# A change to a kernel

A Trainium2 kernel in raw Bass. Each change is traced through the code before it is run; then its result is given, and at the end why.

## The inputs

From the reference program:

~~~python
D_MODEL = 1024
BATCH = 1
SEQ = 512
DEPTH = 1
N_META = 16
BLOCK = 128
PAD = BLOCK - N_META
WINDOW = 128
A_HEADS = 8
A_KV_HEADS = 2
A_HEAD_DIM = 64
B_HEADS = 8
B_HEAD_DIM = 64
B_Q_RANK = 256
B_KV_RANK = 128
IDX_HEADS = 4
IDX_DIM = 64
TOPK_MAX = 256
N_BUCKETS = 32
MAX_DISTANCE = 128
TOTAL_HEADS = A_HEADS + B_HEADS
D_FF = -(-8 * D_MODEL // (3 * 256)) * 256
EPS = 1e-6
NEG = -1e30
IN_WIDTHS = (A_HEADS * A_HEAD_DIM, A_KV_HEADS * A_HEAD_DIM, A_KV_HEADS * A_HEAD_DIM,
             B_Q_RANK, B_KV_RANK, IDX_HEADS * IDX_DIM, IDX_DIM, IDX_HEADS, 2 * D_MODEL)
IN_SPLITS = tuple(sum(IN_WIDTHS[:i + 1]) for i in range(len(IN_WIDTHS) - 1))
D_IN = sum(IN_WIDTHS)
HEAD_DIM = 64
A_HEADS_2 = D_MODEL // 256
A_V_DIM = 2 * HEAD_DIM
A_WIDTH = A_HEADS_2 * A_V_DIM
B_HEADS_2 = D_MODEL // 128
B_KV_HEADS = max(1, B_HEADS_2 // 4)
B_GROUP = B_HEADS_2 // B_KV_HEADS
B_WIDTH = B_HEADS_2 * HEAD_DIM
D_FF_2 = -(-8 * D_MODEL // (3 * 256)) * 256
VA_W = A_WIDTH
def setup_inputs(seed=0):
    out = dict(first_inputs(seed))
    for name, value in second_inputs(seed + 1).items():
        if name != "x":
            out[name + "_2"] = value
    return out
def setup_inputs(seed=0):
    import zlib
    import numpy as np
    out = dict(_drawn_inputs(seed))
    spreads = {}
    factors = {'b_gates': 8.0,
     'q_norm_g': 8.0,
     'kv_norm_g': 4.826,
     'idx_k_ln_g': 3.27,
     'idx_k_ln_b': 5.704,
     'sinks': 8.0,
     'norm_mix_2': 3.536,
     'lambda_q1_2': 8.0,
     'lambda_k1_2': 3.091,
     'subln_gain_2': 6.679,
     'sink_logits_2': 64.0,
     'norm_ffn_2': 4.061,
     'norm_final_2': 8.052,
     'lambda_q2_2': 8.0,
     'lambda_k2_2': 8.0}
    for name, (base, spread) in spreads.items():
        noise = np.random.default_rng([zlib.crc32(name.encode()), seed]).standard_normal(out[name].shape)
        drawn = base * np.exp(spread * noise) if base else spread * noise
        out[name] = jnp.asarray(drawn.astype(out[name].dtype))
    for name, factor in factors.items():
        out[name] = (out[name] * factor).astype(out[name].dtype)
    return out
~~~

## The kernel

This version passes the check below. Parts that the changes do not touch are left out, as marked.

~~~python
from contextlib import ExitStack
import numpy as np
import concourse.bass as bass
from concourse import mybir
F32 = mybir.dt.float32
F32R = mybir.dt.float32r
BF16 = mybir.dt.bfloat16
I32 = mybir.dt.int32
ACT = mybir.ActivationFunctionType
ALU = mybir.AluOpType
AX_X = mybir.AxisListType.X
P = 128
D = 1024
KD = D // P
SEQ = 512
HT = SEQ // 2
NB = SEQ // P
META = 16
NKEY = META + SEQ
MC = NB
FF = 2816
FPARTS = (8, 8, 6)
assert sum(FPARTS) * P == FF
NFH = max(FPARTS)
HD = 64
# ... lines 26 to 41 left out
HN_ROW = 576
# ... lines 43 to 60 left out
def feed_forward(l):
    return [f for ab, n in zip("abc", FPARTS) for f in ((f"gu{l}{ab}", 2 * n, KD, 1), (f"dn{l}{ab}", KD, n, 1))]
GATE_PLAIN = (4, 0, 0)
assert all((n - m) % 2 == 0 for n, m in zip(FPARTS, GATE_PLAIN))
def gate_pairs_before(l, part):
    counts = [(n - m) // 2 for n, m in zip(FPARTS, GATE_PLAIN)]
    return (l - 1) * sum(counts) + sum(counts[:part])
# ... lines 68 to 73 stand in the diff
          ("gates1", 2 * KD, KD, 1), ("br1", 2 * KD, 4, 1), ("out1", KD, KD, 1),
          *feed_forward(1),
# ... lines 76 to 79 left out
PAIRS = {n: s // 2 for n, s, _, _ in PHASES}
LOADS = {n: d for n, _, _, d in PHASES}
PAIR0, LOAD0, AFTER = {}, {}, {}
_pairs = _loads = 0
for _i, (_n, _s, _kc, _d) in enumerate(PHASES):
    PAIR0[_n], LOAD0[_n] = _pairs, _loads
# ... lines 86 to 88 left out
POOL_LOW = ("iq1", "aq1", "uq1", "gates1", "qa2", "qb2", "gates2")
ROWS = [("attn_norm_g", KD), ("ffn_norm_g", KD), ("final_norm_g", KD), ("norm_mix_2", KD), ("norm_ffn_2", KD),
        ("norm_final_2", KD), ("b_gates", 2 * KD), ("q_norm_g", 2), ("subln_gain_2", 1)]
ROW = {}
# ... lines 93 to 100 left out
        self.eng, self.sem, self.n, self.off = eng, sem, 0, 0
    def link(self, ins):
        ins.then_inc(self.sem, 1)
        self.n += 1
        self.eng.wait_ge(self.sem, self.off + self.n)
# ... lines 106 to 168 left out
def build(nc, t, out):
    with ExitStack() as ctx:
        def sem(name):
            return ctx.enter_context(nc.semaphore(name))
# ... lines 173 to 175 left out
        def at(name, shape, offset, dt=F32):
            n = int(np.prod(shape[1:])) * size[dt]
            assert offset + n <= nc.sbuf_usable_end, (name, offset + n - nc.sbuf_usable_end)
            return nc.alloc_sbuf_tensor_at(name, shape, dt, offset=offset), -(-(offset + n) // 32) * 32
# ... lines 180 to 183 left out
        stage = keep("stage", [P, 2, NFH * P])
# ... lines 185 to 187 left out
        R = Rk[:, META:NKEY]
# ... lines 189 to 215 left out
        lam, mask = lam_mask[:, 0:4], lam_mask[:, 4:5]
# ... lines 217 to 230 left out
        hn = hn_rows[:, :, :, HN_ROW - NKEY:]
        oA, o = at("oA", [P, 2, 4, SEQ], hn0, F32R)
        oB, _ = at("oB", [P, 2, 4, SEQ], o, F32R)
# ... lines 234 to 243 left out
        squares, _ = at("squares", [P, D], ar0)
# ... lines 245 to 256 left out
        vB, _ = at("vB", [P, NB, NH * HD], o1)
# ... lines 258 to 269 left out
        on, o4 = at("on", [P, NB, SEQ], o2)
# ... lines 271 to 276 left out
        selm, _ = at("selm", [P, NB, NKEY], o, BF16)
        diag, _ = at("diag", [P, NB, P], o)
        diag_r, o6 = at("diag_r", [P, 2, NB, P], o, F32R)
        sq, o6 = at("sq", [P, SEQ], o6)
        sqacc, _ = at("sqacc", [P, 2, SEQ], tail)
# ... lines 282 to 290 left out
        yw, _ = at("yw", [P, NB, SEQ], o)
# ... lines 292 to 304 left out
        yn, _ = at("yn", [P, NB, SEQ], tail)
# ... lines 306 to 309 left out
        mix32, _ = at("mix32", [P, 3, SEQ], o)
        hid, o = at("hid", [P, 2, NFH, SEQ], ar0, F32R)
        ft, o = at("ft", [P, 5, SEQ], o)
        part_z, o = at("part_z", [P, SEQ], o)
        sums0 = o
        wsum, o = at("wsum", [P, 4 * SEQ], sums0)
# ... lines 316 to 319 left out
        ta, o = at("ta", [P, KD // 2, HT], o)
        tb, o = at("tb", [P, KD // 2, HT], o)
        assert o <= tail
# ... lines 323 to 328 stand in the diff
        yout, _ = at("yout", [P, NB, D], gate0)
        psL = ctx.enter_context(nc.psum_tensor("psL", [P, 2, 512], F32))
        psS = ctx.enter_context(nc.psum_tensor("psS", [P, 4, 512], F32))
        def x_bank(k):
            return (psL[:, k % 2, :], psS[:, 2 + k % 2, :])[k // 2 % 2]
# ... lines 334 to 337 left out
        def kz_banks(c):
            return psT if c % 2 else psL
        def vB_bank(c):
            return (psL[:, 0, :], psL[:, 1, :], psT[:, 0, :], psT[:, 1, :], psL[:, 0, :])[c]
        psT = ctx.enter_context(nc.psum_tensor("psT", [P, 2, 512], F32))
        def fin_bank(n, half):
# ... lines 344 to 349 stand in the diff
        fB_row = nc.dram_tensor("bias_row_B", [NH, LEN_B], F32).ap()
        fA_dram = nc.dram_tensor("bias_by_distance_A", [P, NH, LEN_A + 1], F32).ap()
        fB_dram = nc.dram_tensor("bias_by_distance_B", [P, NH, LEN_B + 1], F32).ap()
        w_in = [sem(f"w_in{b}") for b in range(2)]
        hi = [sem(f"hi{b}") for b in range(2)]
        lo = [sem(f"lo{b}") for b in range(2)]
        mm = [sem(f"mm{b}") for b in range(2)]
        ev = [sem(f"ev{b}") for b in range(2)]
        x_in = [sem(f"x_in{q}") for q in range(4)]
        dve_own = sem("dve_own")
        pool_own = sem("pool_own")
        meta_in, g1_in, rows_in, tab_in, vec_in, wuk_in, lam_in, lam_sum = [
            sem(n) for n in "meta_in g1_in rows_in tab_in vec_in wuk_in lam_in lam_sum".split()]
        consts, zeros, gvec_t, gvec_ok, x_t, x_high, xT_act, xT_dve, xlo, x_sq, meta_t, metaT_ok, mhi, mlo = [
            sem(n) for n in "consts zeros gvec_t gvec_ok x_t x_high xT_act xT_dve xlo x_sq meta_t metaT_ok mhi mlo".split()]
        f_mm, fA_ok, f_row, f_out, biasA_in, biasB_in = [sem(n) for n in "f_mm fA_ok f_row f_out biasA_in biasB_in".split()]
        diag_ok, bcast, R_ok, ssq_in, ssq_mm = [
            sem(n) for n in "diag_ok bcast R_ok ssq_in ssq_mm".split()]
        nat_t, nat_taken, nat_ok, key_t, key_taken, bqhi, bqlo = [
            sem(n) for n in "nat_t nat_taken nat_ok key_t key_taken bqhi bqlo".split()]
        kz_mm, kz_even, kz_odd, vB_mm, vB_a, vB_d, cm8_ok, biasM_ok, vm8_ok = [
            sem(n) for n in "kz_mm kz_even kz_odd vB_mm vB_a vB_d cm8_ok biasM_ok vm8_ok".split()]
        lg_mm, lg_taken, lg_used = [sem(n) for n in "lg_mm lg_taken lg_used".split()]
# ... lines 373 to 391 stand in the diff
        block = ctx.enter_context(nc.Block())
        def by_rows(w, k0=0, kc=None):
            v = w.rearrange("(k p) n -> p k n", p=P)
            return v if kc is None else v[:, k0:k0 + kc, :]
        win1, win2 = by_rows(t["w_in"][0]), by_rows(t["w_in_2"][0])
        @block.sync
        def _(sp):
            def load(name, i, b, src, col, piece=0, width=P):
                kc = KC[name]
                slot = stage[:, b, 0:kc * P].rearrange("p (k n) -> p k n", k=kc)
                if piece == 0 and not (name == "kv1" and isinstance(i, int) and i == 0):
                    sp.wait_ge(lo[b], PAIR0[name] + i)
                sp.dma_start(slot[:, :, piece:piece + width], src[:, :, bass.ds(col, width)]).then_inc(w_in[b], 16)
# ... lines 405 to 432 left out
            def layer_rest(l, win, gates_at, wa, wb, wo, wg, wu, wd):
# ... lines 434 to 443 left out
                with sp.Fori(0, PAIRS[f"out{l}"]) as i:
                    for b in range(2):
                        load(f"out{l}", i, b, by_rows(wo), i * (2 * P) + b * P)
                for part, ab in enumerate("abc"):
                    f0 = sum(FPARTS[:part])
# ... lines 449 to 460 stand in the diff
            layer_rest(1, win1, GATES1_COL, t["w_branch_a"][0], t["w_branch_b"][0], t["w_out"][0],
                       t["w_ffn_gate"][0], t["w_ffn_up"][0], t["w_ffn_down"][0])
            with sp.Fori(0, PAIRS["kv2"] - 1) as i:
                for b in range(2):
                    load("kv2", i, b, win2, i * (2 * P) + (512 + b * P))
# ... lines 466 to 485 left out
        def _(pool):
            own = Tally(pool, pool_own)
# ... lines 488 to 516 left out
            def low(name, i, b):
                pool.wait_ge(hi[b], PAIR0[name] + i + 1)
                n = KC[name] * P
                pool.tensor_tensor(wl[:, b, 0:n], stage[:, b, 0:n], wh[:, b, 0:n].bitcast(F32), ALU.subtract).then_inc(lo[b], 1)
# ... lines 521 to 553 left out
            def mask_bias(j):
                i, h, K, _ = la_units[j]
                pool.wait_ge(sel_ok, i + 1)
                if j >= 4:
                    pool.wait_ge(ph["la"]["neg"], j - 3)
                pool.tensor_tensor(biasM[:, j % 4, 0:K], biasB[:, h, NKEY - K:NKEY], selm[:, i, 0:K], ALU.subtract).then_inc(biasM_ok, 1)
            la_units = list(latent_units())
            for b in range(2):
                pool.wait_ge(mm[b], PAIR0["br1"])
# ... lines 563 to 568 stand in the diff
                      allow_small_or_imprecise_dtypes=True).then_inc(dist_ok, 1)
            def bias_unit(j):
                i, h = divmod(j, 4)
                if i >= 2:
                    pool.wait_ge(ph["df"]["neg"], 8 * (i - 1))
                pool.tensor_scalar(biasD[i % 2][:, h, META:NKEY], dist[:, 3 * P - P * i:3 * P - P * i + SEQ],
                                   -(2.0 ** (-8.0 * (h + 1) / 4)), None, ALU.mult).then_inc(biasD_ok, 1)
            def stack_maps_meta(u):
                i, h = divmod(u, 4)
                pool.wait_ge(df_sum, u + 1)
                if h == 0 and i >= 2:
                    pool.wait_ge(ph["df"]["pt"], META_TURN[4][i - 2] + 1)
                pool.tensor_copy(m8d[:, i % 2, h * META:(h + 1) * META], W6[:, u % 3, 0, 0:META]).then_inc(ph["df"]["meta"], 1)
# ... lines 582 to 610 left out
            pool.wait_ge(dist_ok, 3)
            pool.memset(biasW[:, :, 0:META], 0.0)
            pool.memset(biasW[:, :, META + WIN2:], 0.0)
            for u in range(2, 16):
# ... lines 615 to 617 left out
                elif u < 4:
                    bias_window(2 * u - 4, 2 * u - 2)
# ... lines 620 to 625 stand in the diff
            act.dma_start(rows[0:KD, :], t["attn_norm_g"].rearrange("a (k p) -> (a k) p", p=P)).then_inc(g1_in, 16)
            act.dma_start(metain[:, 0, :], t["meta_tokens"]).then_inc(meta_in, 16)
            act.dma_start(metain[:, 1, :], t["meta_tokens_2"]).then_inc(meta_in, 16)
            def high(name, i, b):
                act.wait_ge(w_in[b], 16 * (LOAD0[name] + LOADS[name]) + i * (16 * LOADS[name]))
                if not (name == "kv1" and isinstance(i, int) and i == 0):
                    act.wait_ge(mm[b], PAIR0[name] + i)
                n = KC[name] * P
                act.activation(wh[:, b, 0:n], stage[:, b, 0:n], ACT.Copy).then_inc(hi[b], 1)
            def high_next(name, i, last):
                if not last:
                    high(name, i + 1, 0)
                elif AFTER[name]:
                    high(AFTER[name], 0, 0)
# ... lines 640 to 681 left out
            high("kv1", 1, 0)
            act.wait_ge(bcast, 1)
            act.activation(R, psT[:, 1, :], ACT.Copy).then_inc(R_ok, 1)
# ... lines 685 to 691 stand in the diff
            for k in range(2):
                g = ROW["q_norm_g"] + k
                act.activation(bqg[:, 0, k, :], bqT[:, k, :], ACT.Copy, scale=gvec[:, g:g + 1]).then_inc(bqhi, 1)
            for i in range(2):
                high("aq1", 0, i)
# ... lines 697 to 700 left out
            act.activation(cT[:, 0:META], psT[:, 0, 0:META], ACT.Copy).then_inc(key_taken, 1)
            def relu_of(u0, u1):
                for u in range(u0, u1):
                    K = META + P * (u // 4 + 1)
# ... lines 705 to 743 left out
            def mask_block(i):
                K = META + P * (i + 1)
# ... lines 746 to 802 left out
            def branches(l):
                name, m0 = f"br{l}", (l - 1) * KD
                def pair(i, last):
# ... lines 806 to 819 left out
            def squares_and_gain(name, norm, grow):
                def chunk(i, b):
                    act.wait_ge(ev[b], PAIR0[name] + i + 1)
                    act.wait_ge(h_sq2, 2 * i + (squares_cleared(norm) + b))
                    act.activation(hn[:, 0, bass.ds(2 * i + b, 1), META:], hT[:, bass.ds(2 * i + b, 1), :], ACT.Copy,
                                   scale=gvec[:, bass.ds(2 * i + (grow + b), 1)]).then_inc(hg_hi, 1)
                    act.activation(sq[:], hT[:, bass.ds(2 * i + b, 1), :], ACT.Square).then_inc(h_sq, 1)
                    act.activation(hg[:, bass.ds(2 * i + b, 1), :], hT[:, bass.ds(2 * i + b, 1), :], ACT.Copy,
                                   scale=gvec[:, bass.ds(2 * i + (grow + b), 1)]).then_inc(hg_ok, 1)
                def pair(i, last):
                    high(name, i, 1)
                    chunk(i, 0)
                    high_next(name, i, last)
                    chunk(i, 1)
# ... lines 834 to 843 stand in the diff
                act.wait_ge(w_in[1], 16 * (LOAD0[name] + LOADS[name]) + i * (16 * LOADS[name]))
                act.wait_ge(mm[1], PAIR0[name] + i)
                act.activation(wh[:, 1, SEQ:2 * SEQ], stage[:, 1, SEQ:2 * SEQ], ACT.Copy).then_inc(hi[1], 1)
# ... lines 847 to 857 stand in the diff
                    high_next(name, 0, False)
                for i in range(plain):
                    if i:
                        high_next(name, i, False)
                    act.wait_ge(ev[0], PAIR0[name] + i + 1)
                    act.activation(ft[:, 1, :], ft[:, 0, :], ACT.Tanh, scale=0.5).then_inc(t_ok, 1)
# ... lines 864 to 866 left out
                        token_sum_high(l, 3)
# ... lines 868 to 909 stand in the diff
            only_high("dn1a")
# ... lines 911 to 914 left out
            def chunk1(i, b):
                act.wait_ge(ev[b], PAIR0[name] + i + 1)
                act.wait_ge(h_sq2, 2 * i + (squares_cleared(1) + b))
                n = bass.ds(2 * i + b, 1)
                act.activation(hn[:, 0, n, META:], hT[:, n, :], ACT.Copy, scale=g12[:, n]).then_inc(hg_hi, 1)
                act.activation(tmp[:, 0, :], hT[:, n, :], ACT.Square)
                act.activation(tmp[:, 1, :], hT[:, n, :], ACT.Square,
                               scale=gvec[:, bass.ds(2 * i + (ROW["final_norm_g"] + b), 1)]).then_inc(h_sq, 1)
# ... lines 923 to 975 left out
            def chunk2(i, b):
# ... lines 977 to 979 left out
                act.activation(hgf[:, bass.ds(2 * i + b, 1), :], hT[:, bass.ds(2 * i + b, 1), :], ACT.Copy,
                               scale=gvec[:, bass.ds(2 * i + (ROW["norm_final_2"] + b), 1)]).then_inc(fin_gain, 1)
# ... lines 982 to 1020 left out
        def _(v):
# ... lines 1022 to 1024 left out
            def low(name, i, b, by_pool=POOL_LOW):
                if name in by_pool:
                    return
                v.wait_ge(hi[b], PAIR0[name] + i + 1)
                n = KC[name] * P
                v.tensor_tensor(wl[:, b, 0:n], stage[:, b, 0:n], wh[:, b, 0:n].bitcast(F32), ALU.subtract).then_inc(lo[b], 1)
            def low_next(name, i, last):
                if not last:
                    low(name, i + 1, 0)
                elif AFTER[name]:
                    low(AFTER[name], 0, 0)
            def done(name, i, b):
                v.wait_ge(mm[b], PAIR0[name] + i + 1)
# ... lines 1038 to 1169 left out
            low("iq1", 0, 0, ())
            take_scaled("bq1", 0, 1, bqT[:, 1, :], R)
            low("iq1", 0, 1, ())
            v.wait_ge(ev[0], PAIR0["bq1"] + 1)
            v.wait_ge(ev[1], PAIR0["bq1"] + 1)
# ... lines 1175 to 1181 stand in the diff
            v.wait_ge(nat_t, 1)
            for n, dst in enumerate((cn, ikn, avn)):
                dv.link(v.tensor_copy(dst[:, 0:NB, :], psS[:, n, :].rearrange("p (c f) -> p c f", c=NB)))
                ins = v.tensor_copy(dst[0:META, MC, :], psT[0:META, 0, n * P:(n + 1) * P])
# ... lines 1186 to 1233 left out
            def add_logits(u0, u1):
                for u in range(u0, u1):
                    i, h = divmod(u, 4)
                    K = META + P * (i + 1)
# ... lines 1238 to 1271 left out
            def top_rounds(j):
                for i, n in SELECTION[j]:
                    K = META + P * (i + 1)
# ... lines 1275 to 1286 left out
                v.tensor_tensor(st[:, 2, :], sinkb[:, l, :], negm[:, i * NH:(i + 1) * NH], ALU.add).then_inc(p["es"], 1)
# ... lines 1288 to 1306 left out
            for j in range(len(units) + 4):
                for u in (j, j + 1) if j < len(units) and j % 2 == 0 else ():
                    i, h, _, W, _ = units[u]
# ... lines 1310 to 1340 left out
                v.tensor_copy(dst[:, i % 2, h * META:(h + 1) * META], cols).then_inc(p["meta"], 1)
            units = list(latent_units())
            p = ph["la"]
            for t in range(len(units) // 2 + 4):
                for u in (2 * t, 2 * t + 1) if 2 * t < len(units) else ():
                    i, h, K, _ = units[u]
# ... lines 1347 to 1368 left out
            def branches(l):
                name, m0 = f"br{l}", (l - 1) * KD
                def pair(i, last):
# ... lines 1372 to 1405 left out
            def out_project(l, norm, hg0, grow):
# ... lines 1407 to 1414 left out
                def pair(i, last):
# ... lines 1416 to 1425 left out
            def token_sum(l, n):
# ... lines 1427 to 1429 left out
                out_, a, b = ((ta, hg[:, lower, HT:], hg[:, lower, 0:HT]), (tb, hg[:, upper, HT:], ta[:]),
                              (ta, hg[:, upper, 0:HT], tb[:]), (tb, hg[:, upper, HT:], hg[:, lower, HT:]))[n]
                v.tensor_tensor(out_[:], a, b, ALU.subtract).then_inc(xt_sum, 1)
                v.wait_ge(xt_sum, 4 * (l - 1) + n + 1)
            def token_sum_low(l, n):
                v.wait_ge(xt_hi, 4 * (l - 1) + n + 1)
# ... lines 1436 to 1456 stand in the diff
                v.wait_ge(hi[1], PAIR0[name] + i + 1)
                v.tensor_tensor(wl[:, 1, SEQ:2 * SEQ], stage[:, 1, SEQ:2 * SEQ], wh[:, 1, SEQ:2 * SEQ].bitcast(F32), ALU.subtract).then_inc(lo[1], 1)
            def opened(i, f0, gated, tanh):
                v.wait_ge(t_ok, f0 + i + 1)
                dv.link(v.scalar_tensor_tensor(out=gated, in0=tanh, scalar=1.0, in1=gated, op0=ALU.add, op1=ALU.mult))
            def times_up(name, i, b, up, f0, gated, between=None):
                done(name, up, b)
                v.tensor_tensor(ft[:, 3, :], psL[:, b, :], R, ALU.mult).then_inc(ev[b], 1)
                if between:
# ... lines 1466 to 1477 stand in the diff
                        new_rms(head[0])
                        diagonals_split(diag_r, rs[:, 0:4]).then_inc(diag_ok, 1)
                        token_sum(l, 0)
                        v.wait_ge(bcast, head[1])
                        v.tensor_copy(R, psT[:, 1, :]).then_inc(R_ok, 1)
# ... lines 1483 to 1491 left out
                    v.tensor_tensor(ft[:, 0, :], psL[:, 0, :], R, ALU.mult).then_inc(ev[0], 1)
                    if i:
                        low_next(name, i, False)
                    opened(i, f0, ft[:, 0, :], ft[:, 1, :])
                    if i == 1:
                        token_sum_low(l, 0)
                        token_sum(l, 2)
                    elif i == 2:
# ... lines 1500 to 1566 stand in the diff
            swiglu(1, 0, (2, 3))
            down(1, 0)
# ... lines 1569 to 1686 left out
            for j in range(len(units) + 6):
                for u in (j, j + 1) if j < len(units) and j % 2 == 0 else ():
                    i, h, _, n, _, _, b, _ = units[u]
                    W = n + META
# ... lines 1691 to 1711 left out
                    v.tensor_tensor(y16, y16, spread(rs[:], P), ALU.mult).then_inc(ph["df"]["es"], 1)
# ... lines 1713 to 1764 left out
        def _(pe):
            def product(name, i, b, x, meta=0, made=None, between={}):
                pe.wait_ge(lo[b], PAIR0[name] + i + 1)
                if not (name == "kv1" and isinstance(i, int) and i == 0):
                    pe.wait_ge(ev[b], PAIR0[name] + i)
                kc = KC[name]
                parts = [(psL[:, b, :], META, NKEY)] if x is hn else [(psL[:, b, :], 0, SEQ)]
                if meta:
                    half = NKEY // 2
                    parts = [(psS[:, 2 * b + 1, 0:half], half, NKEY), (psS[:, 2 * b, 0:half], 0, half)]
                for m, (dst, c0, c1) in enumerate(parts):
                    if m and meta > 1:
                        pe.wait_ge(mlo, meta - 1)
                    for k in range(kc):
                        if (m, k) in between:
                            between[m, k]()
                        if made and m == 0:
                            pe.wait_ge(made[0], made[1] + k + 1)
                        for n, (w, part) in enumerate(((wh, 0), (wh, 1), (wl, 0))):
                            ins = pe.matmul(dst, w[:, b, k * P:(k + 1) * P], x[:, part, k, c0:c1], start=k + n == 0, stop=k == kc - 1 and n == 2)
                ins.then_inc(mm[b], 1)
            def products(name, x, first=0, meta=0, made=None):
# ... lines 1787 to 1794 left out
                else:
                    for i in range(first, PAIRS[name]):
                        for b in range(2):
                            product(name, i, b, x, meta=meta)
            def half_product(dst, weights, c0, x, add=False):
                whi, wlo = weights
                for k in range(KD // 2):
                    cols = slice(c0 + k * P, c0 + (k + 1) * P)
# ... lines 1803 to 1835 stand in the diff
                return ins
            def spread_split(bank, d):
                for part in range(2):
                    ins = pe.matmul(psT[:, bank, :], ones_r[:], d[:, part].rearrange("p n c -> p (n c)"), start=part == 0, stop=part == 1)
# ... lines 1840 to 1936 left out
            def logits(t):
                def unit():
# ... lines 1939 to 1943 left out
                    K = META + P * (i + 1)
# ... lines 1945 to 1998 left out
            for j in range(len(units) + 3):
                if j < len(units) and j % 2 == 0:
                    if j:
                        pe.wait_ge(p["neg"], j)
                    for u in (j, j + 1):
                        i, h, k0, W, _ = units[u]
# ... lines 2005 to 2055 left out
            def latent_scores(t):
                u0 = 2 * t
                i, h, K, _ = units[u0]
# ... lines 2059 to 2115 left out
            def layer_rest(l, ssq0, norm):
# ... lines 2117 to 2133 left out
                product(name, 0, 0, hn, made=(hg_lo, KD * (2 * l - 2)), between={(0, 5): norm_sums})
                product(name, 0, 1, hn, between={(0, 4): norm_spread})
                for i in range(1, GATE_PLAIN[0]):
# ... lines 2137 to 2144 stand in the diff
            def sums_of_both():
                pe.wait_ge(h_sq2, squares_cleared(1) + KD)
# ... lines 2147 to 2219 left out
            for j in range(len(units) + 4):
# ... lines 2221 to 2224 left out
                for u in (j, j + 1) if j < len(units) and j % 2 == 0 else ():
                    i, h, lo_c, W, wcol, mcol, _, _ = units[u]
# ... lines 2227 to 2336 left out
~~~

## The check

Each version is built for the chip and then run in the instruction-level simulator with its race detector on. The run must end, and the outputs must be finite and agree with the reference within bounds. A version can fail by a data race, a semaphore race, a deadlock, NaN or inf, wrong values, a read of memory that it has not written, or a refusal by the build. The simulator fills memory that was never written with NaN and refuses most reads of bytes that still belong to an earlier tile. The race detector takes semaphore waits and drains, with what follows from them, as order. Queue order serves between TensorE's matmuls and transposes, except in the row-tile case below; on another engine it does not order a compute instruction's write after an earlier compute instruction's read, whatever the distance. It also counts as data races, when nothing orders them, two engines on one PSUM bank and 32-partition quadrant, reads included; two matmuls from different row tiles of one tiling mode into one bank and quadrant; and two Pool instructions in which different Q7 cores both read or both write the same 16 partitions, the cores being counted from each operand's start partition. A wait on an engine's compute instruction covers its earlier compute instructions. Most reads of SBUF or PSUM bytes last written under another tensor's name are refused, padding included.

## Change 1, to the kernel above

~~~diff
--- before.py
+++ after.py
@@ -68,6 +68,8 @@
 def gate_pairs(l, part):
     first = gate_pairs_before(l, part)
     return [(p, first + (p - GATE_PLAIN[part]) // 2) for p in range(GATE_PLAIN[part], FPARTS[part], 2)]
+def pair_list(l, part):
+    return [e for i, n in gate_pairs(l, part) for e in ((i, 2 * n, False), (i + 1, 2 * n + 1, True))]
 def before_part(l, part):
     return (l - 1) * sum(FPARTS) + sum(FPARTS[:part])
 PHASES = [("kv1", 4, KD, 1), ("bq1", 2, KD, 1), ("iq1", 2, KD, 1), ("aq1", 4, KD, 2), ("uq1", 4, 2, 1),
@@ -323,6 +325,7 @@
         tanh2, o = at("tanh2", [P, SEQ], tail + 2 * SEQ * 4)
         part_x, o = at("part_x", [P, SEQ], o)
         assert o <= tail + 4 * SEQ * 4
+        inner2, _ = at("inner2", [P, SEQ], o)
         xt, o = at("xt", [P, 2, 4, KD // 2, HT], gate0, F32R)
         assert o <= hn0
         hgf, _ = at("hgf", [P, KD, SEQ], hn0)
@@ -344,6 +347,8 @@
             return ((psS[:, 2, :], psS[:, 3, :]), (psL[:, 0, :], psL[:, 1, :]), (psS[:, 0, :], psS[:, 1, :]), (psT[:, 0, :], psS[:, 2, :]))[n][half]
         def heads_bank(m, i):
             return psT[:, i, :] if m == 3 and i < 2 else psS[:, i - 2, :] if m == 3 else psS[:, i, :]
+        def pair_banks(up):
+            return (psL[:, 1, 0:HT], psL[:, 0, 0:HT], psT[:, 0, 0:HT], psT[:, 1, 0:HT]) if up else [psS[:, n, 0:HT] for n in range(4)]
         def last_bank(half, b):
             return (psS if half else psL)[:, b, 0:HT]
         fA_row = nc.dram_tensor("bias_row_A", [NH, LEN_A], F32).ap()
@@ -373,19 +378,20 @@
         sel_ok, top_ok = sem("sel_ok"), sem("top_ok")
         th_ok = [sem(f"th_ok{b}") for b in range(2)]
         ph = {}
-        for n in ("w1", "la", "df", "w2"):
-            ph[n] = {k: sem(f"{n}_{k}") for k in "s neg p pt ptx pv meta es on".split()}
+        for n, unused in (("w1", "meta"), ("la", "es"), ("df", ""), ("w2", "")):
+            ph[n] = {k: sem(f"{n}_{k}") for k in "s neg p pt ptx pv meta es on".split() if k != unused}
         oT_mm, o_hi, o_lo = [sem(n) for n in "oT_mm o_hi o_lo".split()]
         mix_ok, mix_hi, mix_lo, t_ok, hid_ok, hid_hi, hid_lo = [
             sem(n) for n in "mix_ok mix_hi mix_lo t_ok hid_ok hid_hi hid_lo".split()]
         h_sq, h_sq2, hg_hi, hg_lo = [sem(n) for n in "h_sq h_sq2 hg_hi hg_lo".split()]
-        biasD_ok, biasW_ok, dist_ok, df_sum, y_sq, lam_e = [
-            sem(n) for n in "biasD_ok biasW_ok dist_ok df_sum y_sq lam_e".split()]
+        biasD_ok, biasW_ok, dist_ok, df_sum, y_sq = [
+            sem(n) for n in "biasD_ok biasW_ok dist_ok df_sum y_sq".split()]
         recip_ok, kbm_ok = sem("recip_ok"), sem("kbm_ok")
         gate_rest_in, rest_hi = sem("gate_rest_in"), sem("rest_hi")
         hg_ok, xt_sum, xt_hi, xt_lo = [sem(n) for n in "hg_ok xt_sum xt_hi xt_lo".split()]
         ws_sum, ws_hi, ws_lo = [sem(n) for n in "ws_sum ws_hi ws_lo".split()]
         acc_x, acc_y, out_x, out_y, out_z, gate_ok = [sem(n) for n in "acc_x acc_y out_x out_y out_z gate_ok".split()]
+        upper_ok, open_ok, gated_ok = [sem(n) for n in "upper_ok open_ok gated_ok".split()]
         fin_gain, fin_rms, fin_out = sem("fin_gain"), sem("fin_rms"), sem("fin_out")
         last_mm, last_add, last_sq, last_sum_ok = sem("last_mm"), sem("last_add"), sem("last_sq"), sem("last_sum_ok")
         fin_t, fin_ok = [sem("fin_t0"), sem("fin_t1")], [sem("fin_ok0"), sem("fin_ok1")]
@@ -449,12 +455,12 @@
                     for i in range(GATE_PLAIN[part]):
                         load(f"gu{l}{ab}", i, 0, by_rows(wg), (f0 + i) * P)
                         load(f"gu{l}{ab}", i, 1, by_rows(wu), (f0 + i) * P)
-                    for i, n in gate_pairs(l, part):
+                    for i, q, up in pair_list(l, part):
+                        if q:
+                            sp.wait_ge(ws_sum, 2 * q)
                         for b in range(2):
-                            load(f"gu{l}{ab}", i, b, by_rows(wg), (f0 + i + b) * P)
-                        sp.wait_ge(ws_sum, 2 * n + 2)
-                        for b in range(2):
-                            load(f"gu{l}{ab}", i + 1, b, by_rows(wu), (f0 + i + b) * P)
+                            load(f"gu{l}{ab}", i, b, by_rows(wu if up else wg), (f0 + i - up + b) * P)
+                    sp.wait_ge(ws_sum, 2 * q + 2)
                     with sp.Fori(0, PAIRS[f"dn{l}{ab}"]) as i:
                         for b in range(2):
                             load(f"dn{l}{ab}", i, b, by_rows(wd, f0, FPARTS[part]), i * (2 * P) + b * P)
@@ -563,6 +569,41 @@
             pool.wait_ge(biasB_in, 4 * 16)
             for j in range(len(la_units)):
                 mask_bias(j)
+            def weight_sums(name, i, q, half):
+                a11, a12 = stage[:, 0, 0:SEQ], stage[:, 0, SEQ:2 * SEQ]
+                a21, a22 = stage[:, 1, 0:SEQ], stage[:, 1, SEQ:2 * SEQ]
+                s1, s2, s4, s3 = [wsum[:, n * SEQ:(n + 1) * SEQ] for n in range(4)]
+                if half == 0:
+                    for b in range(2):
+                        pool.wait_ge(w_in[b], 16 * (LOAD0[name] + LOADS[name] + i * LOADS[name]))
+                if q:
+                    pool.wait_ge(ws_lo, 2 * (q - 1) + half + 1)
+                if half == 0:
+                    own.link(pool.tensor_tensor(s1, a21, a22, ALU.add))
+                    pool.tensor_tensor(s2, s1, a11, ALU.subtract).then_inc(ws_sum, 1)
+                else:
+                    pool.wait_ge(ws_sum, 2 * q + 1)
+                    pool.tensor_tensor(s3, a11, a21, ALU.subtract)
+                    pool.tensor_tensor(s4, a12, s2, ALU.subtract).then_inc(ws_sum, 1)
+            def gate_rms(n):
+                for m in range(2):
+                    pool.wait_ge(open_ok, 2 * n + m + 1)
+                    pool.tensor_tensor(ft[:, 2 * m, :], ft[:, 2 * m, :], R, ALU.mult).then_inc(gated_ok, 1)
+            def feed_sums(l):
+                pool.wait_ge(xt_sum, 4 * l)
+                for part, ab in enumerate("abc"):
+                    name, entries = f"gu{l}{ab}", pair_list(l, part)
+                    for half in range(2):
+                        weight_sums(name, *entries[0][0:2], half)
+                    for e, (i, q, up) in enumerate(entries):
+                        nxt = entries[e + 1][0:2] if e + 1 < len(entries) else None
+                        if nxt:
+                            weight_sums(name, *nxt, 0)
+                        if up:
+                            gate_rms(q // 2)
+                        if nxt:
+                            weight_sums(name, *nxt, 1)
+            feed_sums(1)
             pool.wait_ge(ev[1], PAIR0["kv2"] + 1)
             pool.memset(m8d[:, :, 4 * META:], 0.0).then_inc(zeros, 1)
             pool.iota(dist[:], pattern=[[-1, DIST]], base=3 * P, channel_multiplier=1,
@@ -620,6 +661,7 @@
                 else:
                     bias_window(u - 8, u - 7)
             lows("gates2")
+            feed_sums(2)
         @block.scalar
         def _(act):
             act.preload_act_table(ACT.Exp)
@@ -685,7 +727,7 @@
             high("kv1", 1, 1)
             high_next("kv1", 1, True)
             act.wait_ge(lam_sum, 1)
-            act.activation(lam[:, 2:4], lam[:, 0:2], ACT.Exp).then_inc(lam_e, 1)
+            act.activation(lam[:, 2:4], lam[:, 0:2], ACT.Exp).then_inc(lam_sum, 1)
             only_high("bq1")
             high("iq1", 0, 1)
             act.wait_ge(ssq_in, 1)
@@ -834,10 +876,10 @@
                 with act.Fori(0, PAIRS[name] - 1) as i:
                     pair(i, False)
                 pair(PAIRS[name] - 1, True)
-            def sum_high(pair, half):
-                act.wait_ge(ws_sum, 2 * pair + half + 1)
-                if pair:
-                    act.wait_ge(acc_x, 3 * pair)
+            def sum_high(q, half):
+                act.wait_ge(ws_sum, 2 * q + half + 1)
+                if q:
+                    act.wait_ge(acc_x, 3 * (q - 1) + 2 + half)
                 cols = slice(half * KD * P, (half + 1) * KD * P)
                 act.activation(wsh[:, cols], wsum[:, cols], ACT.Copy).then_inc(ws_hi, 1)
             def second_high(name, i):
@@ -847,11 +889,11 @@
             def token_sum_high(l, n):
                 act.wait_ge(xt_sum, 4 * (l - 1) + n + 1)
                 act.activation(xt[:, 0, TOKEN_SUMS[n]], (ta, tb)[n % 2][:], ACT.Copy).then_inc(xt_hi, 1)
-            def inner_high(i, f0):
+            def inner_high(i, f0, inner=ft[:, 4, :]):
                 act.wait_ge(hid_ok, f0 + i + 1)
-                act.activation(hid[:, 0, i, :], ft[:, 4, :], ACT.Copy).then_inc(hid_hi, 1)
+                act.activation(hid[:, 0, i, :], inner, ACT.Copy).then_inc(hid_hi, 1)
             def swiglu(l, part):
-                name, f0, pairs_ = f"gu{l}{'abc'[part]}", before_part(l, part), gate_pairs(l, part)
+                name, f0, entries = f"gu{l}{'abc'[part]}", before_part(l, part), pair_list(l, part)
                 plain = GATE_PLAIN[part]
                 if plain:
                     high(name, 0, 1)
@@ -868,42 +910,53 @@
                     if i < plain - 1:
                         high(name, i + 1, 1)
                     else:
-                        sum_high(pairs_[0][1], 0)
-                        second_high(name, pairs_[0][0])
-                        sum_high(pairs_[0][1], 1)
+                        sum_high(entries[0][1], 0)
+                        second_high(name, entries[0][0])
                     if i == 1:
                         token_sum_high(l, 2)
                     inner_high(i, f0)
                 if not plain:
-                    sum_high(pairs_[0][1], 0)
-                    second_high(name, pairs_[0][0])
-                    sum_high(pairs_[0][1], 1)
-                for i, n in pairs_:
-                    last = i == pairs_[-1][0]
-                    act.wait_ge(acc_x, 3 * n + 1)
-                    act.activation(part_x[:, 0:HT], psS[:, 0, 0:HT], ACT.Copy).then_inc(out_x, 1)
-                    high(name, i + 1, 0)
+                    sum_high(entries[0][1], 0)
+                    second_high(name, entries[0][0])
+                def second_tile(i, q, up):
+                    if up:
+                        inner_high(i, f0, inner2[:])
+                    else:
+                        act.wait_ge(gate_ok, q + 2)
+                        act.activation(tanh2[:], ft[:, 2, :], ACT.Tanh, scale=0.5).then_inc(t_ok, 1)
+                for e, (i, q, up) in enumerate(entries):
+                    last = e == len(entries) - 1
+                    x, _, y, z = pair_banks(up)
+                    sum_high(q, 1)
+                    act.wait_ge(acc_x, 3 * q + 1)
+                    if e:
+                        act.wait_ge(ev[0], PAIR0[name] + i)
+                    act.activation(part_x[:, 0:HT], x, ACT.Copy).then_inc(out_x, 1)
+                    if e:
+                        second_tile(*entries[e - 1])
+                    act.wait_ge(acc_y, 2 * q + 1)
+                    if e:
+                        act.wait_ge(ev[1], PAIR0[name] + i)
+                    act.activation(part_z[:, HT:], y, ACT.Copy).then_inc(out_y, 1)
+                    high_next(name, i, last)
+                    act.wait_ge(acc_x, 3 * q + 2)
+                    if e:
+                        act.wait_ge(upper_ok, q)
+                    act.activation(part_x[:, HT:], x, ACT.Copy).then_inc(out_x, 1)
+                    if not last:
+                        sum_high(q + 1, 0)
                     act.wait_ge(mm[1], PAIR0[name] + i + 1)
-                    act.activation(part_z[:, 0:HT], psS[:, 3, 0:HT], ACT.Copy).then_inc(out_z, 1)
-                    act.wait_ge(acc_y, 2 * n + 1)
-                    act.activation(part_z[:, HT:], psS[:, 2, 0:HT], ACT.Copy).then_inc(out_y, 1)
-                    high(name, i + 1, 1)
-                    act.wait_ge(acc_x, 3 * n + 2)
-                    act.activation(part_x[:, HT:], psS[:, 0, 0:HT], ACT.Copy).then_inc(out_x, 1)
-                    act.wait_ge(gate_ok, 2 * n + 1)
-                    act.activation(ft[:, 1, :], ft[:, 0, :], ACT.Tanh, scale=0.5).then_inc(t_ok, 1)
-                    act.wait_ge(gate_ok, 2 * n + 2)
-                    act.activation(tanh2[:], ft[:, 2, :], ACT.Tanh, scale=0.5).then_inc(t_ok, 1)
+                    act.activation(part_z[:, 0:HT], z, ACT.Copy).then_inc(out_z, 1)
                     if not last:
-                        sum_high(n + 1, 0)
-                    high_next(name, i + 1, last)
-                    inner_high(i, f0)
-                    if not last:
-                        sum_high(n + 1, 1)
-                        second_high(name, i + 2)
+                        second_high(name, i + 1)
                     elif part == 2:
                         high(f"dn{l}c", 0, 1)
-                    inner_high(i + 1, f0)
+                    if up:
+                        inner_high(i - 1, f0)
+                    else:
+                        act.wait_ge(gate_ok, q + 1)
+                        act.activation(ft[:, 1, :], ft[:, 0, :], ACT.Tanh, scale=0.5).then_inc(t_ok, 1)
+                second_tile(*entries[-1])
             branches(1)
             squares_and_gain("out1", 0, ROW["ffn_norm_g"])
             swiglu(1, 0)
@@ -1175,7 +1228,7 @@
             dv.link(v.tensor_tensor(sq[:], bqT[:, 0, :], bqT[:, 0, :], ALU.mult))
             dv.link(v.tensor_tensor(tmp[:, 0, :], bqT[:, 1, :], bqT[:, 1, :], ALU.mult))
             v.tensor_tensor(sq[:], sq[:], tmp[:, 0, :], ALU.add).then_inc(ssq_in, 1)
-            v.wait_ge(lam_e, 1)
+            v.wait_ge(lam_sum, 2)
             dv.link(v.tensor_tensor(neglam[:], lam[:, 3:4], lam[:, 2:3], ALU.subtract))
             dv.link(v.tensor_scalar(neglam[:], neglam[:], -LAMBDA0, None, ALU.add))
             v.wait_ge(zeros, 1)
@@ -1436,21 +1489,8 @@
                 m = TOKEN_SUMS[n]
                 v.tensor_tensor(xt[:, 1, m], (ta, tb)[n % 2][:], xt[:, 0, m].bitcast(F32), ALU.subtract).then_inc(xt_lo, 1)
                 v.wait_ge(xt_lo, 4 * (l - 1) + n + 1)
-            def weight_sums(name, i, pair):
-                for b in range(2):
-                    v.wait_ge(w_in[b], 16 * (LOAD0[name] + LOADS[name]) + i * (16 * LOADS[name]))
-                a11, a12 = stage[:, 0, 0:SEQ], stage[:, 0, SEQ:2 * SEQ]
-                a21, a22 = stage[:, 1, 0:SEQ], stage[:, 1, SEQ:2 * SEQ]
-                s1, s2, s4, s3 = [wsum[:, n * SEQ:(n + 1) * SEQ] for n in range(4)]
-                dv.link(v.tensor_tensor(s1, a21, a22, ALU.add))
-                v.tensor_tensor(s2, s1, a11, ALU.subtract).then_inc(ws_sum, 1)
-                v.wait_ge(ws_sum, 2 * pair + 1)
-                v.tensor_tensor(s3, a11, a21, ALU.subtract)
-                v.tensor_tensor(s4, a12, s2, ALU.subtract).then_inc(ws_sum, 1)
-            def sum_low(pair, half):
-                v.wait_ge(ws_hi, 2 * pair + half + 1)
-                if pair:
-                    v.wait_ge(acc_x, 3 * pair)
+            def sum_low(q, half):
+                v.wait_ge(ws_hi, 2 * q + half + 1)
                 cols = slice(half * KD * P, (half + 1) * KD * P)
                 v.tensor_tensor(wsl[:, cols], wsum[:, cols], wsh[:, cols].bitcast(F32), ALU.subtract).then_inc(ws_lo, 1)
             def second_low(name, i):
@@ -1466,12 +1506,12 @@
                     between()
                 v.wait_ge(ev[b], PAIR0[name] + up + 1)
                 v.scalar_tensor_tensor(out=ft[:, 4, :], in0=gated, scalar=0.5, in1=ft[:, 3, :], op0=ALU.mult, op1=ALU.mult).then_inc(hid_ok, 1)
-            def inner_low(i, f0):
+            def inner_low(i, f0, inner=ft[:, 4, :]):
                 v.wait_ge(hid_hi, f0 + i + 1)
-                v.tensor_tensor(hid[:, 1, i, :], ft[:, 4, :], hid[:, 0, i, :].bitcast(F32), ALU.subtract).then_inc(hid_lo, 1)
+                v.tensor_tensor(hid[:, 1, i, :], inner, hid[:, 0, i, :].bitcast(F32), ALU.subtract).then_inc(hid_lo, 1)
             def swiglu(l, part, head=None):
-                name, f0, pairs_ = f"gu{l}{'abc'[part]}", before_part(l, part), gate_pairs(l, part)
-                first, pair0 = pairs_[0]
+                name, f0, entries = f"gu{l}{'abc'[part]}", before_part(l, part), pair_list(l, part)
+                first, q0, _ = entries[0]
                 for i in range(first):
                     if i == 0:
                         low(name, i, 1)
@@ -1500,67 +1540,81 @@
                         token_sum(l, 3)
                         token_sum_low(l, 2)
                     elif i == first - 1:
-                        weight_sums(name, first, pair0)
-                        sum_low(pair0, 0)
+                        sum_low(q0, 0)
                         second_low(name, first)
                     times_up(name, i, 1, i, f0, ft[:, 0, :], (lambda: low(name, i + 1, 1)) if i < first - 1 else None)
-                    if i == first - 1:
-                        sum_low(pair0, 1)
                     inner_low(i, f0)
-                for i, n in pairs_:
-                    last = i == pairs_[-1][0]
-                    done(name, i, 0)
-                    v.wait_ge(out_x, 2 * n + 1)
-                    v.tensor_tensor(ft[:, 0, 0:HT], psS[:, 1, 0:HT], part_x[:, 0:HT], ALU.add).then_inc(ev[0], 1)
-                    low(name, i + 1, 0)
-                    low(name, i + 1, 1)
-                    v.wait_ge(acc_y, 2 * n + 2)
-                    v.wait_ge(out_x, 2 * n + 2)
-                    dv.link(v.tensor_tensor(ft[:, 0, HT:], psS[:, 2, 0:HT], part_x[:, HT:], ALU.add))
-                    v.tensor_tensor(ft[:, 0, :], ft[:, 0, :], R, ALU.mult).then_inc(gate_ok, 1)
-                    v.wait_ge(acc_x, 3 * n + 3)
-                    v.wait_ge(out_y, n + 1)
-                    v.wait_ge(out_z, n + 1)
-                    v.tensor_tensor(ft[:, 2, :].rearrange("p (a t) -> p a t", a=2), psS[:, 0, 0:HT].unsqueeze(1).broadcast_to([P, 2, HT]),
+                def product_of(n, m, i, inner):
+                    v.wait_ge(gated_ok, 2 * n + m + 1)
+                    v.scalar_tensor_tensor(out=inner, in0=ft[:, 2 * m, :], scalar=0.5, in1=ft[:, 3, :], op0=ALU.mult, op1=ALU.mult).then_inc(hid_ok, 1)
+                def second_tile(i, q, up):
+                    x = pair_banks(up)[0]
+                    sum_ = ft[:, 3 if up else 2, :]
+                    if up:
+                        v.wait_ge(hid_ok, f0 + i)
+                    v.wait_ge(acc_x, 3 * q + 3)
+                    v.wait_ge(out_y, q + 1)
+                    v.wait_ge(out_z, q + 1)
+                    v.tensor_tensor(sum_.rearrange("p (a t) -> p a t", a=2), x.unsqueeze(1).broadcast_to([P, 2, HT]),
                                     part_z[:].rearrange("p (a t) -> p a t", a=2), ALU.add).then_inc(ev[1], 1)
                     v.wait_ge(ev[1], PAIR0[name] + i + 1)
-                    v.tensor_tensor(ft[:, 2, :], ft[:, 2, :], R, ALU.mult).then_inc(gate_ok, 1)
-                    v.wait_ge(gate_ok, 2 * n + 2)
-                    opened(i, f0, ft[:, 0, :], ft[:, 1, :])
-                    opened(i + 1, f0, ft[:, 2, :], tanh2[:])
+                    if up:
+                        product_of(q // 2, 1, i, inner2[:])
+                    else:
+                        v.tensor_tensor(sum_, sum_, R, ALU.mult).then_inc(gate_ok, 1)
+                        v.wait_ge(gate_ok, q + 2)
+                def last_steps(i, q, up):
+                    if up:
+                        inner_low(i - 1, f0)
+                        inner_low(i, f0, inner2[:])
+                    else:
+                        for m in range(2):
+                            v.wait_ge(t_ok, f0 + i + m + 1)
+                            v.scalar_tensor_tensor(out=ft[:, 2 * m, :], in0=(ft[:, 1, :], tanh2[:])[m], scalar=1.0, in1=ft[:, 2 * m, :],
+                                                   op0=ALU.add, op1=ALU.mult).then_inc(open_ok, 1)
+                for e, (i, q, up) in enumerate(entries):
+                    last = e == len(entries) - 1
+                    _, x1, y, _ = pair_banks(up)
+                    sum_ = ft[:, 3 if up else 0, :]
+                    if e:
+                        second_tile(*entries[e - 1])
+                    sum_low(q, 1)
+                    if e:
+                        last_steps(*entries[e - 1])
+                    done(name, i, 0)
+                    v.wait_ge(out_x, 2 * q + 1)
+                    v.tensor_tensor(sum_[:, 0:HT], x1, part_x[:, 0:HT], ALU.add).then_inc(ev[0], 1)
+                    low_next(name, i, last)
                     if not last:
-                        weight_sums(name, i + 2, n + 1)
-                    times_up(name, i, 0, i + 1, f0, ft[:, 0, :])
-                    low_next(name, i + 1, last)
-                    if not last:
-                        sum_low(n + 1, 0)
-                    inner_low(i, f0)
-                    if not last:
-                        sum_low(n + 1, 1)
-                    times_up(name, i + 1, 1, i + 1, f0, ft[:, 2, :])
-                    if not last:
-                        second_low(name, i + 2)
+                        sum_low(q + 1, 0)
+                        second_low(name, i + 1)
                     elif part == 2:
                         low(f"dn{l}c", 0, 1)
-                    inner_low(i + 1, f0)
+                    v.wait_ge(acc_y, 2 * q + 2)
+                    v.wait_ge(out_x, 2 * q + 2)
+                    v.tensor_tensor(sum_[:, HT:], y, part_x[:, HT:], ALU.add).then_inc(upper_ok, 1)
+                    v.wait_ge(upper_ok, q + 1)
+                    if up:
+                        product_of(q // 2, 0, i - 1, ft[:, 4, :])
+                    else:
+                        v.tensor_tensor(sum_, sum_, R, ALU.mult).then_inc(gate_ok, 1)
+                second_tile(*entries[-1])
+                last_steps(*entries[-1])
             def add_down(name, i, b):
                 done(name, i, b)
                 n = bass.ds(2 * i + b, 1)
                 v.tensor_tensor(hT[:, n, :], hT[:, n, :], psL[:, b, :], ALU.add).then_inc(ev[b], 1)
             def down(l, part):
                 name, nxt = f"dn{l}{'abc'[part]}", f"gu{l}{'abc'[part + 1]}"
-                first, pair0 = gate_pairs(l, part + 1)[0]
+                first, q0, _ = pair_list(l, part + 1)[0]
                 def pair(i, last):
                     low(name, i, 1)
                     add_down(name, i, 0)
                     low_next(name, i, last)
                     if last:
-                        weight_sums(nxt, first, pair0)
-                        sum_low(pair0, 0)
+                        sum_low(q0, 0)
                         second_low(nxt, first)
                     add_down(name, i, 1)
-                    if last:
-                        sum_low(pair0, 1)
                 pairs(name, pair)
             branches(1)
             out_project(1, 0, 0, ROW["ffn_norm_g"])
@@ -1803,33 +1857,33 @@
                     for n, (w, part) in enumerate(((whi, 0), (whi, 1), (wlo, 0))):
                         ins = pe.matmul(dst, w[:, cols], x(part, k), start=not add and k + n == 0, stop=k == KD // 2 - 1 and n == 2, skip_group_check=True)
                 return ins
-            def gate_pair(name, i, n, l):
+            def tile_pair(name, i, q, up, l):
                 first, second, mixed = (wh[:, 0], wl[:, 0]), (wh[:, 1], wl[:, 1]), (wsh[:], wsl[:])
-                x, y, z = psS[:, 0, 0:HT], psS[:, 2, 0:HT], psS[:, 3, 0:HT]
+                x, x1, y, z = pair_banks(up)
                 def rows_of(k0, t0):
                     return lambda part, k: hn[:, part, k0 + k, META + t0:META + t0 + HT]
                 def token_sums(m):
                     return lambda part, k: xt[:, part, m, k, :]
                 pe.wait_ge(lo[0], PAIR0[name] + i + 1)
-                if n:
-                    pe.wait_ge(out_z, n)
-                    pe.wait_ge(gate_ok, 2 * n)
+                for b in range(2):
+                    pe.wait_ge(ev[b], PAIR0[name] + i - 1)
+                if q >= 2:
+                    pe.wait_ge(upper_ok, q - 1)
+                    pe.wait_ge(out_z, q - 1)
                 half_product(x, first, 0, rows_of(0, 0)).then_inc(acc_x, 1)
-                half_product(psS[:, 1, 0:HT], first, SEQ, rows_of(KD // 2, 0)).then_inc(mm[0], 1)
+                pe.wait_ge(ws_lo, 2 * q + 1)
+                pe.wait_ge(xt_lo, 4 * l)
+                half_product(y, mixed, 0, token_sums(0)).then_inc(acc_y, 1)
+                half_product(x1, first, SEQ, rows_of(KD // 2, 0)).then_inc(mm[0], 1)
+                pe.wait_ge(out_x, 2 * q + 1)
+                half_product(x, mixed, SEQ, token_sums(1), add=True).then_inc(acc_x, 1)
                 pe.wait_ge(lo[1], PAIR0[name] + i + 1)
-                pe.wait_ge(xt_lo, 4 * l)
                 half_product(z, second, SEQ, token_sums(3)).then_inc(mm[1], 1)
-                pe.wait_ge(ws_lo, 2 * n + 1)
-                half_product(y, mixed, 0, token_sums(0)).then_inc(acc_y, 1)
-                pe.wait_ge(out_x, 2 * n + 1)
-                half_product(x, mixed, SEQ, token_sums(1), add=True).then_inc(acc_x, 1)
-                pe.wait_ge(ws_lo, 2 * n + 2)
-                pe.wait_ge(out_y, n + 1)
+                pe.wait_ge(ws_lo, 2 * q + 2)
+                pe.wait_ge(out_y, q + 1)
                 half_product(y, mixed, 2 * SEQ, rows_of(KD // 2, HT), add=True).then_inc(acc_y, 1)
-                pe.wait_ge(out_x, 2 * n + 2)
+                pe.wait_ge(out_x, 2 * q + 2)
                 half_product(x, mixed, 3 * SEQ, token_sums(2), add=True).then_inc(acc_x, 1)
-                for b in range(2):
-                    product(name, i + 1, b, hn)
             def sums(which, col):
                 for n in range(NB):
                     ins = pe.matmul(psT[:, 1, col + n:col + n + 1], which[:, n * P:(n + 1) * P], ones[:, 0:1], start=True, stop=True)
@@ -2137,8 +2191,8 @@
                     for b in range(2):
                         product(name, i, b, hn)
                 for part, ab in enumerate("abc"):
-                    for i, n in gate_pairs(l, part):
-                        gate_pair(f"gu{l}{ab}", i, n, l)
+                    for i, q, up in pair_list(l, part):
+                        tile_pair(f"gu{l}{ab}", i, q, up, l)
                     if (l, ab) != (2, "c"):
                         products(f"dn{l}{ab}", hid, made=(hid_lo, before_part(l, part)))
             layer_rest(1, 2, 0)
~~~

### Trace

1. Hunks in order.
- `pair_list`: each gate pair becomes a gate entry (q=2n) and an up entry (q=2n+1).
- `inner2`: 2 KiB after `part_x`.
- `pair_banks`: even entries use psS 0..3; odd entries use psL1, psL0, psT0, psT1.
- Semaphores: w1_meta, la_es, lam_e go; upper_ok, open_ok, gated_ok come.
- SP: the loads now wait on ws_sum per entry.
- Pool: `weight_sums` moves here, with `gate_rms` and `feed_sums`, writing wsum and ft 0/2.
- ACT: lam_sum is reused, and swiglu is reordered.
- DVE: swiglu and down are reordered.
- PE: `tile_pair` replaces `gate_pair` and the up products.

2. Counts. Layer 1 part a has gate pairs (4,0),(6,1), so entries (4,0,F),(5,1,T),(6,2,F),(7,3,T). Part b has q=4..11 with i=0..7, and part c q=12..17 with i=0..5. Each entry gives mm[0], mm[1], ev[0], ev[1], lo and hi one increment per buffer, so `PAIR0[name] + i` still counts. Layer 2 starts at q=18 (n=9), as `gate_pairs_before` gives. Columns: for an up entry `f0 + i - up + b` is the pair's own tile and the next. They agree.

3. Is stage overwritten while Pool reads it? SP waits `ws_sum, 2 * q` before loading entry q, which is every sum of earlier entries, plus lo[b] inside `load`. After the last entry comes `2 * q + 2`, before the down loads. Pool's reads wait both w_in. Closed.

4. wsum reuse. Half 0 of q waits ws_lo 2(q-1)+1, the DVE read of s1,s2; DVE had waited ws_hi, so the ACT read is covered. Half 1 waits ws_lo 2(q-1)+2. Pool's own read of s2 by `s4` precedes ws_sum 2q+2, on which the next load waited, and Pool waits that load. s1 before s2 is held by `own.link`, s2 before s4 by `ws_sum, 2 * q + 1`. Both operands start at partition 0, so no Q7 cores cross, and no operand is PSUM.

5. wsh/wsl reuse. Half 0 is read by y's first group and by x's second (acc_x 3(q-1)+2); half 1 by y's add and x's third (acc_x 3q). `acc_x, 3 * (q - 1) + 2 + half` gives exactly these, and DVE follows through ws_hi.

6. PSUM. q=0 writes psS. q=1 (i=5) writes psL and waits ev[b] ≥ PAIR0+4, which plain product 3 raised. q=2 waits ev[b] ≥ PAIR0+5, upper_ok 1, out_z 1: entry 0's x, x1, y and z readers; out_y was awaited inside entry 0. Part b q=5 waits ev[b] ≥ PAIR0, so the last `add_down` has read psL. Down product b=0 writes psL0, last read as x1 with ev[0]; b=1 writes psL1, read as x with ev[1]. That assignment holds. psT[:,1] held the broadcast that DVE copied into R well before ev reached PAIR0+4. No two groups share a bank, so each add keeps its written-bits. DVE takes one PSUM operand per instruction.

7. Algebra. Lower half: x after group 1 plus x1. Upper half: y complete plus x after group 2. Second tile: x complete plus part_z, whose halves are z and y's first group. These are the earlier expressions. For up, R is left out of ft3, but `gate_rms` multiplies the opened gate by R, so the product still carries R for both factors.

8. ft and inner buffers on DVE, where queue order does not serve. ft0 is rewritten at the next even entry; its last reader `product_of(.,0)` is followed by `inner_low` waiting hid_hi. ft3 is rewritten in `second_tile` after `hid_ok, f0 + i`, the count product 0 raises (f0+(i-1)+1). ft4 and inner2 are read by `inner_low`, rewritten after `v.wait_ge(upper_ok, q + 1)`, a later DVE instruction that covers them. tanh2 is rewritten after gate_ok q+2, raised after the old read. ft2 is read last by product 1, covered by hid_hi.

9. ACT buffers. part_x lower waits ev[0] PAIR0+i; part_x upper waits upper_ok q; part_z waits ev[1] PAIR0+i. At e=0 of parts b and c these waits are absent, but acc_x of that entry follows PE's down products, which waited the last hid_lo, raised after all those DVE reads. Closed.

10. Deadlock, first trips. Pool: sums q0 both halves, q1 half 0 (ws_lo 1) and half 1 (ws_lo 2), q2 half 0 (ws_lo 3), gate_rms 0, q2 half 1 (ws_lo 4). Could DVE entry 1 need something behind gate_rms? It does `second_tile(e0)`, `sum_low(1,1)`, `last_steps(e0)` raising open_ok to 2, then `sum_low(2,0)`, which needs Pool's q2 half 0, placed before gate_rms. Only then comes product 0 on gated_ok 1. ACT entry 1 runs tanh2 before its second out_x, so t_ok arrives. ACT `sum_high(2,0)` needs ws_sum 5, its load needs lo[1] of entry 1, from DVE entry 0's `second_low`. No cycle.

11. Middle and last trips. PE entry q: y needs ws_lo 2q+1, supplied in DVE entry q-1; y's add needs ws_lo 2q+2, supplied at the top of DVE entry q. DVE's first wait there, `second_tile(q-1)`, needs acc_x 3q only. Last entry: `low_next` takes the down's buffer 0, loaded after ws_sum 2q+2; the trailing `second_tile` and `last_steps` give hid_lo its final counts. In part b, q=4 half 0 is loaded after the last down's lo, and ACT raises ws_hi 9 at swiglu's start, before DVE needs it for `add_down(…,1)`. PE's last down product does not depend on that add.

12. Pool placement. `feed_sums(1)` follows mask_bias, after gates1's lows by `mm[b] ≥ PAIR0["br1"]`, and precedes the kv2 work; `feed_sums(2)` follows `lows("gates2")`. Pool can now write wsum before DVE's plain step 3 finishes. It first waits `xt_sum, 4 * l`, past the last read of hg. ta and tb are allocated from `o` after wsum; the lines between are left out.

13. lam_sum: ACT waits 1 and adds one, DVE waits 2. This is right if the hidden producer increments once; that line is left out. Three semaphores leave and three come. Uses of w1's meta or la's es are not visible among fixed-key lines.

14. inner2 lies at tail+8192 up to tail+10240, past the bound that `assert o <= tail + 4 * SEQ * 4` gives part_x. What lives there during the feed-forward hangs on lines left out. Nothing printed shows an overlap.

15. Weighing. No printed line opens a race, cycle or value error. The riskiest new access is inner2 beyond the old bound. Its rewrites are ordered by `v.wait_ge(upper_ok, q + 1)` and hid_hi, while its placement stays unseen. Next is Pool's early write of wsum, closed by `pool.wait_ge(xt_sum, 4 * l)`. The forecast is a pass, with the remaining doubt on the hidden layout and removed semaphores.

Verdict before the run: it passes the check (chance of passing: 72 in 100).

### Result

The version passed the check. It also gave the right result on a Trainium2 chip.

## Why change 1 passed

A near version failed with a data race:

~~~text
RaceCondition: Single-core race (core 0)
WRITE(ft_157) without proper synchronization with prior op READ(ft_157) which is DVE instruction #657, but this WRITE is only synchronized with DVE instructions through #656.
Prior Instruction I-5552 : DVE TensorScalarPtr wait:S[gated_ok]>=1 out=[dt.float32@ft_157_set+2048:[[2560, 128], [1, 512]]] in=[dt.float32@ft_157_set:[[2560, 128], [1, 512]], 0.5, dt.float32@ft_157_set+1536:[[2560, 128], [1, 512]]] op0=AluOpType.mult reverse0=False op1=AluOpType.mult reverse1=False apply_transpose=False is_tensor_scalar_addr=False is_scalar_tensor_tensor=True is_tensor_tensor_scan=False negate_second_output=False  update:S[hid_ok]++1
[cut]
~~~

From that version to this one:

~~~diff
--- before.py
+++ after.py
@@ -1551,4 +1551,6 @@
                     x = pair_banks(up)[0]
                     sum_ = ft[:, 3 if up else 2, :]
+                    if up:
+                        v.wait_ge(hid_ok, f0 + i)
                     v.wait_ge(acc_x, 3 * q + 3)
                     v.wait_ge(out_y, q + 1)
~~~

The easiest place to break is `ft[:, 3, :]` on DVE. In an up entry, the first `product_of(q // 2, 0, i - 1, ft[:, 4, :])` reads it. Then `second_tile` with `up` true writes the next tile's sum over it: `sum_ = ft[:, 3 if up else 2, :]`.

The stated check gives the rule: on an engine other than TensorE, queue order does not order a compute instruction's write after an earlier compute instruction's read. So DVE must wait for its own read.

The line that does this is `v.wait_ge(hid_ok, f0 + i)`. The product for tile i-1 raises `hid_ok` to f0 + i. For the first pair (f0 = 0, i = 5), four plain tiles give 4 and this product gives 5, so the wait is exact.

The near version lacks only that wait. Its message shows DVE #657 waiting `S[gated_ok]>=1`, with inputs at ft and ft+1536 and output at ft+2048. In units of 512 these are `ft[:, 0, :]`, `ft[:, 3, :]` and `ft[:, 4, :]`: the first such product. The write was synchronised only through #656, likely the add that raises `upper_ok`. The writer is not named in the message; it is likely the up `second_tile` sum.

`acc_x`, `out_y` and `out_z` come from PE and ACT and do not cover that product.

The trace in hindsight. Step 8 decided it: it names the `ft3` rewrite, the wait on `hid_ok, f0 + i` and the right count. Step 15 then ranks `inner2` and the early `wsum` write as riskiest, though the near version broke at `ft3`.

Step 11 is false where it says `second_tile(q-1)` "needs acc_x 3q only". It also waits `out_y` ≥ q and `out_z` ≥ q, and for an up entry `hid_ok` ≥ f0 + i, with i that entry's index. ACT and the preceding DVE product supply these, so the absence of a cycle stands.

Steps 12, 13 and 14 rested on left-out lines: the layout around `ta`, the `lam_sum` producer and the removed semaphores, and what lives near `inner2`. The pass settles these for the simulated run, and the chip run gave the right result.

To carry over, when a change lets a second DVE tile reuse a scratch slice that an earlier DVE product reads, check that before the rewrite DVE waits on that product's increment, on that of a later DVE compute instruction or on one that follows from either, or drains; under this check, waits on PE or ACT that follow from none of these leave the write unordered.
